# A change to a kernel

A Trainium2 kernel in raw Bass. Each change is traced through the code before it is run; then its result is given, and at the end why.

## The inputs

From the reference program:

~~~python
D_MODEL = 1024
BATCH = 1
SEQ = 128
DEPTH = 2
DEC_BATCH = 1
DEC_SEQ = 512
PAST_LEN = 128
GRID_W = 64
N_EVEN = (DEPTH + 1) // 2
N_ODD = DEPTH // 2
NA_HEADS = 8
NA_HEAD_DIM = 64
NA_ROWS = 8
NA_COLS = 16
MLA_HEADS = 8
MLA_Q_RANK = 384
MLA_KV_RANK = 256
MLA_NOPE_DIM = 64
MLA_ROPE_DIM = 32
MLA_V_DIM = 64
RET_HEADS = 4
RET_DK = D_MODEL // RET_HEADS
RET_DV = 2 * D_MODEL // RET_HEADS
RET_CHUNK = 128
FFN_DIM = ((8 * D_MODEL // 3 + 127) // 128) * 128
N_MOD = 9
Q_BLOCK = 128
ROPE_BASE = 10000.0
EPS = 1e-6
NA_WIDTH = NA_HEADS * NA_HEAD_DIM
MLA_OUT = MLA_HEADS * MLA_V_DIM
EVEN_IN = 3 * NA_WIDTH + MLA_Q_RANK + MLA_KV_RANK + MLA_ROPE_DIM
RET_IN = 2 * RET_HEADS * RET_DK + 3 * RET_HEADS * RET_DV
kernel_name = 'hybrid_diffusion_na_mla_retention_step'
_drawn_inputs = setup_inputs
def setup_inputs(seed: int = 0) -> dict:
    key = jax.random.key(seed)
    ks = iter(jax.random.split(key, 32))
    f32 = jnp.float32
    D = D_MODEL
    def nrm(shape, scale):
        return jax.random.normal(next(ks), shape, f32) * scale
    base_decay = jnp.log(1.0 - 2.0 ** (-5.0 - jnp.arange(RET_HEADS, dtype=f32)))
    return {
        'x_prompt': nrm((BATCH, SEQ, D), 1.0),
        'x_sample': nrm((DEC_BATCH, DEC_SEQ, D), 1.0),
        'c': nrm((DEC_BATCH, D), 1.0),
        'cache_na_k': nrm((DEC_BATCH, N_EVEN, PAST_LEN, NA_HEADS, NA_HEAD_DIM), 1.0),
        'cache_na_v': nrm((DEC_BATCH, N_EVEN, PAST_LEN, NA_HEADS, NA_HEAD_DIM), 1.0),
        'cache_mla_ckv': nrm((DEC_BATCH, N_EVEN, PAST_LEN, MLA_KV_RANK), 1.0),
        'cache_mla_krope': nrm((DEC_BATCH, N_EVEN, PAST_LEN, MLA_ROPE_DIM), 1.0),
        'state_ret': nrm((DEC_BATCH, N_ODD, 2, RET_HEADS, RET_DK, RET_DV), 0.5),
        'c_ctx': nrm((D,), 1.0),
        'norm_g': 1.0 + nrm((DEPTH, 3, D), 0.05),
        'ada_w': nrm((DEPTH, D, N_MOD * D), 0.5 * D ** -0.5),
        'ada_b': nrm((DEPTH, N_MOD * D), 0.02),
        'ffn_w13': nrm((DEPTH, 2, D, 2 * FFN_DIM), D ** -0.5),
        'ffn_w2': nrm((DEPTH, 2, FFN_DIM, D), FFN_DIM ** -0.5),
        'mix_w_in': nrm((N_EVEN, D, EVEN_IN), D ** -0.5),
        'mla_q_norm': 1.0 + nrm((N_EVEN, MLA_Q_RANK), 0.05),
        'mla_kv_norm': 1.0 + nrm((N_EVEN, MLA_KV_RANK), 0.05),
        'mla_w_uq': nrm((N_EVEN, MLA_Q_RANK, MLA_HEADS * (MLA_NOPE_DIM + MLA_ROPE_DIM)), MLA_Q_RANK ** -0.5),
        'mla_w_ukv': nrm((N_EVEN, MLA_KV_RANK, MLA_HEADS * (MLA_NOPE_DIM + MLA_V_DIM)), MLA_KV_RANK ** -0.5),
        'na_rpb': nrm((N_EVEN, NA_HEADS, 2 * NA_ROWS - 1, 2 * NA_COLS - 1), 0.05),
        'mix_w_out': nrm((N_EVEN, NA_WIDTH + MLA_OUT, D), (NA_WIDTH + MLA_OUT) ** -0.5),
        'ret_w_in': nrm((N_ODD, D, RET_IN), D ** -0.5),
        'ret_log_decay': base_decay[None, None, :] * (1.0 + nrm((N_ODD, 2, RET_HEADS), 0.1)),
        'ret_w_out': nrm((N_ODD, RET_HEADS * RET_DV, D), (RET_HEADS * RET_DV) ** -0.5),
        'final_norm_g': 1.0 + nrm((D,), 0.05),
    }
def setup_inputs(seed=0):
    import zlib
    import numpy as np
    out = dict(_drawn_inputs(seed))
    spreads = {}
    factors = {'cache_na_k': 3.336,
     'cache_mla_ckv': 6.46,
     'cache_mla_krope': 8.0,
     'mla_q_norm': 8.0,
     'na_rpb': 64.0}
    for name, (base, spread) in spreads.items():
        noise = np.random.default_rng([zlib.crc32(name.encode()), seed]).standard_normal(out[name].shape)
        drawn = base * np.exp(spread * noise) if base else spread * noise
        out[name] = __import__('jax').numpy.asarray(drawn.astype(out[name].dtype))
    for name, factor in factors.items():
        out[name] = (out[name] * factor).astype(out[name].dtype)
    return out
~~~

## The kernel

This version passes the check below. Parts that the changes do not touch are left out, as marked.

~~~python
import math
from contextlib import ExitStack
import numpy as np
import concourse.bass as bass
from concourse import mybir
D = 1024
P = 128
KD = D // P
NCTX, NLAT, PAST = 128, 512, 128
T = NCTX + NLAT
HT = T // 2
NT = T // P
GRID_W = 64
ROWS = NLAT // GRID_W
NAH, NAD, NA_ROWS, NA_COLS = 8, 64, 8, 16
MLH, QR, KVR, NOPE, ROPE, VD = 8, 384, 256, 64, 32, 64
RH, DK, DV = 4, 256, 512
# ... lines 18 to 21 left out
NMOD = 9
# ... lines 23 to 27 left out
PER = [BW // (nf * P) for nf in ROUNDS]
# ... lines 29 to 53 left out
EM_PAIR = [0, 1, 3, 2, 0] + [(e - 4) % 3 for e in range(5, 14)]
# ... lines 55 to 60 left out
NA_BIAS = {1: 0, 2: 320, 3: 320, 4: 704}
NA_BIAS_COLS = 1024
# ... lines 63 to 117 left out
    slot, after = {}, {}
    at, turn = 2 * ((FFN_AT[q] + shift) % RING), FFN_AT[NFFN] + 1
# ... lines 120 to 125 left out
        at, turn = at + halves, turn + 1
# ... lines 127 to 140 left out
    order, at = [], 0
    for hd in range(RH):
# ... lines 143 to 156 left out
def ctx_of(ap):
    return ap[:, 0:NCTX]
def lat_of(ap):
    return ap[:, NCTX:T]
# ... lines 161 to 164 left out
def build(nc, a):
    fp32, f32r = mybir.dt.float32, mybir.dt.float32r
    ALU, ACT, AX = mybir.AluOpType, mybir.ActivationFunctionType, mybir.AxisListType
    ctx = ExitStack()
    with ctx:
        base = -(-nc.sbuf_base // 32) * 32
        cursor = [base]
        def place(name, cols, dt=fp32, at=None):
            off = cursor[0] if at is None else at
            t = nc.alloc_sbuf_tensor_at(name, [P, cols], dt, offset=off)
            if at is None:
                cursor[0] += -(-cols // 8) * 32
            return t[:, :]
# ... lines 178 to 183 left out
        h_at = cursor[0]
# ... lines 185 to 194 left out
        ident = place("ident", P)
# ... lines 196 to 212 left out
        acol = place("acol", 24).rearrange("p (m s) -> p m s", s=3)
        gate = place("gate", 16).rearrange("p (m s) -> p m s", s=2)
# ... lines 215 to 223 stand in the diff
        lgd = place("lgd", 8)
        lgn = place("lgn", 8)
# ... lines 226 to 228 left out
        g2f = place("g2", 6 * 2 * T, f32r)
        g2 = g2f.rearrange("p (k s t) -> p k s t", k=6, s=2)
# ... lines 231 to 274 left out
        pt = over("pt", 5 * NLAT, end).rearrange("p (k q) -> p k q", k=5)
# ... lines 276 to 279 left out
        sb3 = place("sb3", T, at=g_at + 7 * T * 4)
        sbs = [sb01[:, 0, :], sb01[:, 1, :], sb2, sb3]
        qb = place("qb", MLH * T, at=e_h).rearrange("p (k t) -> p k t", k=MLH)
# ... lines 283 to 285 left out
        kb = [kb0[:, h, :] if h < 3 else kb3[:, h - 3, :] for h in range(MLH)]
# ... lines 287 to 289 left out
        ckv2 = h2f[:, 3 * 2 * T:3 * 2 * T + 4 * (PAST + T)].rearrange("p (k s t) -> p k s t", k=2, s=2)
        na_at = em_at + (3 * T + 2 * (PAST + T)) * 4
        va_ctx = place("va_ctx", NLAT, at=na_at)
        bias23 = place("bias23", 2 * NA_BIAS_COLS, at=h_at + (3 * 2 * T + 4 * (PAST + T)) * 4)
        bias = [bias0, bias1, bias23[:, 0:NA_BIAS_COLS], bias23[:, NA_BIAS_COLS:2 * NA_BIAS_COLS]]
        va_tail = place("va_tail", NLAT, at=na_at + NLAT * 4)
# ... lines 296 to 302 stand in the diff
        el[0] = e_h
        rg = over("rg", 2 * NT * DV, e_end).rearrange("p (s t c) -> p s t c", s=2, t=NT)
# ... lines 305 to 317 left out
        ps = ctx.enter_context(nc.psum_tensor("ps", [P, 8, 512], fp32))
        def pair(i, half=HT):
            return bank2(i)[:, 512 - half:512 + half]
# ... lines 321 to 325 left out
        def sem(name):
            names[name] = ctx.enter_context(nc.semaphore(name))
            return names[name]
        wt_load = [sem(f"wt_load{i}") for i in range(RING)]
        wt_hi, wt_lo = sem("wt_hi"), sem("wt_lo")
        wt_free = sem("wt_free")
# ... lines 332 to 363 left out
        esq_done, est_mm = sem("esq_done"), sem("est_mm")
        e_var, e_pow, e_diag, e_rb = sem("e_var"), sem("e_pow"), sem("e_diag"), sem("e_rb")
# ... lines 366 to 371 stand in the diff
        mp_mm = sem("mp_mm")
        kb_rope, q_rope, mq_ev, mk_ev = sem("kb_rope"), sem("q_rope"), sem("mq_ev"), sem("mk_ev")
# ... lines 374 to 399 left out
        def done(n):
            return n + RING + 1
# ... lines 402 to 448 left out
        def keys_of(b, na):
            return P if b == 0 else NA_WINDOW[b][1] + PAST if na else T
        def score_bank(g):
            return ps[:, g % 4, :] if g < NU else bank2(g % 2)
        def buffer_of(g):
            return g % 4 if g < NU else g % 3
        def turned(g):
# ... lines 456 to 470 stand in the diff
        NSTEP = len(STEPS)
        Y_ORDER = sorted(((t, max(i for i, st in enumerate(STEPS) if st[0] == t)) for t in range(NT)),
# ... lines 473 to 475 left out
        def _(sp):
# ... lines 477 to 488 left out
            for i, (kind, n) in enumerate(ORDER):
# ... lines 490 to 500 left out
                if kind == "w":
                    cols = block_cols(n)
# ... lines 503 to 513 left out
        def _(pool):
# ... lines 515 to 605 left out
            for h in range(NAH):
                if h == 2:
                    pool.wait_ge(wt_free, done(EM_AT + 17))
# ... lines 609 to 614 left out
                if h >= 4:
                    pool.wait_ge(s_neg, 10 * ((h - 4) // 2) + 8)
                pool.wait_ge(rows_ld[h % 2], 16 * (h // 2 + 1))
                r3 = rows[:, h % 2, :].rearrange("p (n r) -> p n r", r=ROWS)
                for b, n0, n1, m0 in ((1, 8, 32, 0), (2, 0, 32, 24), (4, 0, 24, 56)):
                    n = n1 - n0
                    dst = bias[h % 4][:, NA_BIAS[b]:NA_BIAS[b] + n * ROWS].rearrange("p (n r) -> p n r", r=ROWS)
                    ins = pool.tensor_tensor(dst, r3[:, n0:n1, :],
                                             colmask[:, m0:m0 + n].rearrange("p (n o) -> p n o", o=1)
                                             .to_broadcast([P, n, ROWS]), ALU.add)
# ... lines 625 to 631 stand in the diff
            norm_pow(3)
            ffn_conditions(2)
            norm_pow(4)
            pool.wait_ge(r_ld, 48)
            for hd in range(RH):
                pool.wait_ge(r_tab, 4 * hd + 2)
                for s in range(2):
                    pool.tensor_tensor(rtab[:, s, :], rtab[:, s, :], rcon[:, 2 + s, :], ALU.mult).then_inc(r_tabm, 1)
# ... lines 640 to 684 left out
        def _(act):
# ... lines 686 to 691 left out
            def split_in(q, n):
                loaded(act, "w", n)
                wait_slot(act, q, ("block", n))
                cols = block_cols(n)
# ... lines 696 to 713 left out
            def norm_sq(k, nn, ready, h=None):
# ... lines 715 to 724 left out
                dst, src = tmp_q[:, sq_slot(k), :], (x_cols if nn < 2 else x)[:, k, :]
                if h is not None:
                    dst, src = half_of(dst, h), half_of(src, h)
# ... lines 728 to 930 left out
            for e in range(13):
# ... lines 932 to 934 left out
                src = pair(EM_PAIR[e])
# ... lines 936 to 941 left out
                if 0 <= j < 5:
# ... lines 943 to 945 left out
                    src = cqr[:, j, :] if j < 3 else ckvr[:, j - 3, PAST:]
# ... lines 947 to 960 left out
            def latent_hi(j):
# ... lines 962 to 965 left out
                else:
                    act.activation(ckv2[:, j - 3, 0, :], ckvr[:, j - 3, :], ACT.Copy).then_inc(c_hi, 1)
            split(n0 + 16 + LEAD, (n0 + 16 + LEAD) % RING)
            act.wait_ge(wt_free, done(n0 + 14))
# ... lines 970 to 972 left out
            act.wait_ge(wt_free, done(n0 + 15))
            latent_hi(2)
            act.wait_ge(wt_free, done(n0 + 16))
            latent_hi(3)
            latent_hi(4)
            def exp_unit(g, na):
                h, b = UNITS[g]
                act.wait_ge(s_neg, g + 1)
                nk, c = keys_of(b, na), buffer_of(g)
                if na and b:
                    act.activation(sbs[c][:, 0:nk], sbs[c][:, 0:nk], ACT.Exp, bias=negmax[:, c:c + 1],
                                   scale=-1.0, accum_out=rsum[:, c:c + 1]).then_inc(s_exp, 1)
                else:
# ... lines 986 to 1010 stand in the diff
            act.wait_ge(em_kr, 1)
            for t in (0, 1, 2, 4):
                act.wait_ge(v_mm, t + 1)
                if t == 2:
                    act.activation(va_na[6][64:128], ps[64:128, V_BANK[t], :], ACT.Copy)
                if t == 4:
                    act.activation(va_na[7][0:64], ps[0:64, V_BANK[t], :], ACT.Copy)
                act.activation(va_ctx if t == 0 else va_na[V_OF[t]], ps[:, V_BANK[t], :], ACT.Copy
                               ).then_inc(v_ev, 1)
            act.wait_ge(v_ev, 4)
# ... lines 1021 to 1032 stand in the diff
            act.wait_ge(out_done, 16 * 6)
            act.wait_ge(c_lo, 5)
            for h in range(MLH):
                act.dma_start(kb[h][64:96, 0:PAST], a["cache_kr"]).then_inc(em_ld4, 16)
            split(n0 + 22 + LEAD, (n0 + 22 + LEAD) % RING)
            for t in range(6):
                if t < 5:
                    act.wait_ge(vb_mm, t + 1)
                else:
                    act.wait_ge(wt_free, done(n0 + 22))
                act.activation(va[:, t, :], ps[:, 2 + t, :], ACT.Copy).then_inc(vb_ev, 1)
            for p in range(4):
                n = n0 + 23 + p
# ... lines 1046 to 1066 stand in the diff
                    split(n + LEAD, (n + LEAD) % RING)
                if j >= 1:
# ... lines 1069 to 1082 left out
            act.dma_start(lgd, a["decay"].rearrange("(o c) -> o c", o=1).to_broadcast([P, 8])).then_inc(r_ld, 16)
# ... lines 1084 to 1111 left out
            for hd in range(RH):
                H = HEADS[hd]
# ... lines 1114 to 1119 left out
                for s in range(2):
                    for u in range(4):
                        lead((H.gb if s else H.gf) + u)
                        for t in RET_KT[u] if s == 0 else ():
                            act.wait_ge(r_kt, NT * hd + t + 1)
                            for d in range(2):
                                ins = act.activation(rkt[:, d, t, :], ps[:, H.ring[t % 3], 0:DK], ACT.Copy,
                                                     scale=kdec[:, d * RH + hd:d * RH + hd + 1])
# ... lines 1128 to 1132 left out
                for i in range(NSTEP):
# ... lines 1134 to 1140 left out
                    act.activation(ron[:, g % 2, :], ps[:, 3 - i % 2, :], ACT.Identity,
                                   bias=hst[:, g % 2, 3:4], scale=hst[:, g % 2, 2:3]).then_inc(r_on, 1)
# ... lines 1143 to 1162 left out
        def _(dve):
            steps = [0]
            def link(ins):
                steps[0] += 1
                ins.then_inc(dve_step, 1)
                dve.wait_ge(dve_step, steps[0])
# ... lines 1169 to 1633 left out
            def latent_lo(j):
                dve.wait_ge(c_hi, j + 1)
                if j < 3:
                    dve.tensor_tensor(ctx_of(cq2[:, j, 1, :]), ctx_of(cqr[:, j, :]),
                                      ctx_of(cq2[:, j, 0, :]).bitcast(fp32), ALU.subtract)
                    dve.tensor_tensor(by_rows(lat_of(cq2[:, j, 1, :])), by_columns(lat_of(cqr[:, j, :])),
                                      by_rows(lat_of(cq2[:, j, 0, :])).bitcast(fp32), ALU.subtract).then_inc(c_lo, 1)
                else:
                    dve.tensor_tensor(ckv2[:, j - 3, 1, :], ckvr[:, j - 3, :], ckv2[:, j - 3, 0, :].bitcast(fp32),
                                      ALU.subtract).then_inc(c_lo, 1)
# ... lines 1644 to 1648 left out
            def scores(g, na):
                h, b = UNITS[g]
                dve.wait_ge(s_mm, g + 1)
                c = buffer_of(g)
                nm = negmax[:, c:c + 1]
                src = score_bank(g)
                if na and b:
                    dve.wait_ge(bias_rdy, h + 1)
                    if g >= 4:
                        dve.wait_ge(t_mm, g - 3)
                    nk, at = keys_of(b, na), NA_BIAS[b]
                    dve.tensor_tensor_reduce(sbs[c][:, 0:nk], src[:, 0:nk], bias[h % 4][:, at:at + nk], -1.0, -NEG,
                                             ALU.add, ALU.min, nm).then_inc(s_neg, 1)
# ... lines 1662 to 1670 stand in the diff
                dve.wait_ge(s_exp, g + 1)
                c = buffer_of(g)
# ... lines 1673 to 1702 stand in the diff
                dve.wait_ge(wt_free, done(n0 + 18 + j))
                for m in (2 * j, 2 * j + 1):
# ... lines 1705 to 1708 left out
            for h in range(MLH):
                dve.tensor_copy(lat_of(kb[h][64:96, PAST:]), rope_mla[0:32])
                dve.tensor_copy(ctx_of(kb[h][64:96, PAST:]), rope_mla[32:64, 0:P]).then_inc(kb_rope, 1)
            dve.wait_ge(rope_ld, 16)
            for p in range(4):
                split(n0 + 23 + p + LEAD)
                for hh in range(2):
                    h = 2 * p + hh
                    dve.wait_ge(mp_mm, h + 1)
                    pq = pair((3 * p + hh) % 4)
                    if h:
# ... lines 1720 to 1736 stand in the diff
            split(RET_AT + 1 + LEAD)
            dve.wait_ge(r_ld, 48)
            link(dve.tensor_scalar(lgn, lgd, -1.0, None, ALU.mult))
            dve.tensor_tensor(lgn, lgn, lgd, ALU.min).then_inc(r_lg, 1)
            def rotate(dst, e, scaled, count, pr):
# ... lines 1742 to 1749 left out
                src = lat_of(pair(pr)).rearrange("p (r c) -> p r c", c=GRID_W)
# ... lines 1751 to 1770 left out
            for hd in range(RH):
                H = HEADS[hd]
# ... lines 1773 to 1775 left out
                for u in range(4):
                    split(H.gf + u + LEAD)
                    for t in RET_AT_TILES[u]:
                        dve.wait_ge(r_at, NT * hd + t + 1)
                        for s in range(2):
                            ins = dve.tensor_tensor(rat[:, s, t, :], ps[:, H.ring[(NT + t) % 3], 0:P], rtab[:, s, :],
# ... lines 1782 to 1793 left out
                for i, (t, s, reads, makes) in enumerate(STEPS):
# ... lines 1795 to 1802 left out
                    if makes:
# ... lines 1804 to 1809 left out
                        else:
# ... lines 1811 to 1814 left out
                            dve.scalar_tensor_tensor(rst[:, s, :], rst[:, s, :], cdec[:, c:c + 1], uu,
                                                     ALU.mult, ALU.add).then_inc(r_supd, 1)
# ... lines 1817 to 1821 left out
                for e in range(3):
                    if hd + 1 < RH:
                        query_key(hd + 1, e)
                    if e < 1:
                        for c in rest:
                            add_directions(c)
                        dve.wait_ge(r_ych, hd + 1)
                        dve.tensor_tensor(g2[:, 0:4, 1, 0:NCTX], ps[:, 0, :].rearrange("p (j t) -> p j t", j=4),
                                          g2[:, 0:4, 0, 0:NCTX].bitcast(fp32), ALU.subtract).then_inc(r_ycl, 1)
                for j in range(4):
                    dve.wait_ge(o_hi, 8 + 4 * hd + j + 1)
                    dve.tensor_tensor(lat_of(g2[:, j, 1, :]), ps[:, 4 + j, :],
                                      lat_of(g2[:, j, 0, :]).bitcast(fp32), ALU.subtract).then_inc(o_lo, 1)
                if hd + 1 < RH:
                    query_key(hd + 1, 3)
                if hd == RH - 1:
                    last_projection(5, None, H.out, mod[:, NMOD + 5], RET_X + 8 * hd, 1, 2)
                    break
                for j in range(4):
                    n = H.out + j
                    split(n + LEAD)
                    dve.wait_ge(wt_free, done(n))
# ... lines 1844 to 1847 left out
        def _(pe):
            def have(n, i=None):
                pe.wait_ge(wt_lo, n + 1 if i is None else i * RING + (n + 1))
            def ch_tile(n, pr, rhs, cols=P, kts=KD, base=0, width=HT, start_wait=None, free=True):
# ... lines 1852 to 2095 left out
            def tok_tiles(n_first, blocks, src, ktot, tiles, bank_of, wait_of, ones_tile=tok_tile, after=None,
# ... lines 2097 to 2114 left out
            def score_mm(g):
                h, b = UNITS[g]
                pe.wait_ge(s_exp, g - 1)
# ... lines 2118 to 2129 stand in the diff
                    pe.wait_ge(s_neg if UNITS[g - 4][1] else s_exp, g - 2)
                rows_of = [slice(64 * v, 64 * v + 64) for v in range(2)]
                lhs = [tok_tile(qa[h // 2][r], b) for r in rows_of]
                keys = [ka[r, h // 2, :] for r in rows_of]
                if b:
# ... lines 2135 to 2138 left out
                    for v in range(2):
                        pe.matmul(score_bank(g + v)[:, nw:nw + PAST], lhs[v], keys[v][:, 0:PAST],
                                  start=True, stop=True).then_inc(s_mm, 1)
                else:
                    for v in range(2):
                        pe.matmul(score_bank(g + v)[:, 0:P], lhs[v], ctx_of(keys[v][:, PAST:]),
                                  start=True, stop=True).then_inc(s_mm, 1)
            def weight_mm(g, na):
                h, b = UNITS[g]
                pe.wait_ge(s_p, g + 1)
                if na and g >= 2:
                    pe.wait_ge(t_ev, g - 1)
                elif not na:
                    pe.wait_ge(t_ev, g)
                src = sbs[buffer_of(g)]
                at = [0] if b == 0 else [c[0] for c in NA_CHUNKS[b]] if na else [kt * P for kt in range(5)]
# ... lines 2155 to 2171 stand in the diff
                else:
                    tiles = [va[:, kt, :] for kt in range(5)]
                last = len(tiles) - 1
                for kt, tile in enumerate(tiles):
                    for v in range(2):
                        out = ps[64 * v:64 * v + 64, 6, (b - 1) * P:b * P] if b else ps[64 * v:64 * v + 64, 7, 0:P]
                        mm = pe.matmul(out, tile[:, (h + v) * 64:(h + v) * 64 + 64], pt[:, kt, pt_cols(g + v)],
                                       start=(kt == 0), stop=(kt == last))
                        if kt == last:
                            mm.then_inc(pv_mm, 1)
            def attend_pairs():
                pe.wait_ge(v_ev, 2)
                pair_scores(2)
                for g in range(0, NU, 2):
                    if g + 4 < NU:
                        pair_scores(g + 4)
# ... lines 2188 to 2219 stand in the diff
                    pe.wait_ge(c_n, 5)
            def first_scores(u):
# ... lines 2222 to 2230 left out
            def out_proj(n, xb, lag, lo, pairs=None, before_last_pair=None):
                for j in range(4):
                    have(n + j)
                    for v in range(2):
# ... lines 2235 to 2240 left out
                        mm = ch_tile(n + j, pr, of_g, kts=4, base=v * 4 * P, free=False, start_wait=(
# ... lines 2242 to 2278 left out
            for p in range(4):
                n = n0 + 23 + p
                have(n)
                for c in range(3 * p, 3 * p + 3):
# ... lines 2283 to 2286 left out
                    if c >= 4:
                        pp, kind = divmod(c - 4, 3)
                        if kind < 2:
                            pe.wait_ge(mq_ev, 2 * pp + kind + 1)
                            pe.wait_ge(q_rope, 2 * pp + kind + 1)
                        else:
                            pe.wait_ge(mk_ev, 2 * pp + 2)
                    if c % 3 < 2:
                        ch_tile(n, c % 4, lambda k, ri: cq2[:, k, ri, :], kts=3, base=c % 3 * 3 * P, free=False
# ... lines 2296 to 2307 stand in the diff
            have(HEADS[0].qk + 2)
            halves([HEADS[0].qk + e for e in range(3)], HEADS[0].pairs[0:3], 4)
            have(HEADS[0].qk + 3)
            ch_tile(HEADS[0].qk + 3, HEADS[0].pairs[3], of_h)
            for hd in range(RH):
                H = HEADS[hd]
# ... lines 2314 to 2319 left out
                def transposed_keys(t):
# ... lines 2321 to 2325 left out
                    for d in range(2):
                        mm = pe.matmul(ps[:, H.ring[t % 3], d * P:(d + 1) * P], tok_tile(rk[:, d, :], t),
                                       ident, is_transpose=True, start=True, stop=True)
# ... lines 2329 to 2429 left out
def stream_blocks(w):
    out = np.zeros((NBLOCKS, P, BW), np.float32)
    at = [0]
    def put(*parts):
        c = 0
        for part in parts:
            k, _, cols = part.shape
# ... lines 2437 to 2461 left out
    na = NAH * NAD
# ... lines 2463 to 2482 left out
    nk, nv = RH * DK, RH * DV
# ... lines 2484 to 2498 left out
def shape_constants():
    f = np.float32
    base = f(10000.0)
    cols, rows = np.arange(NLAT) // ROWS, np.arange(NLAT) % ROWS
    c = {"ident": np.eye(P, dtype=f), "ones": np.ones((P, P), f), "mhalf": np.full((P, 16), -0.5, f)}
    def angles(p, half):
        inv = base ** (-np.arange(half, dtype=f) / f(half))
        return (p.astype(f)[None, :] * inv[:, None]).astype(f)
    ang = np.concatenate([np.tile(angles(p, ROPE // 4), (2, 1)) for p in (rows, cols)])
    sign = np.where(np.arange(ROPE) & (ROPE // 4), 1, -1).astype(f)[:, None]
    t = np.zeros((P, NLAT), f)
# ... lines 2510 to 2516 stand in the diff
        cols = slice(at, at + len(p))
        r[:64, 0, cols] = r[64:, 0, cols] = np.cos(g)
        r[:64, 1, cols] = np.sin(g)
        r[64:, 1, cols] = -np.sin(g)
    r[:, 2:] = r[:, :2] * f(DK ** -0.5)
    c["rope_ret"] = r.reshape(P, -1)
    q = (np.arange(P) // ROWS)[:, None]
# ... lines 2524 to 2596 left out
~~~

## The check

Each version is built for the chip and then run in the instruction-level simulator with its race detector on. The run must end, and the outputs must be finite and agree with the reference within bounds. A version can fail by a data race, a semaphore race, a deadlock, NaN or inf, wrong values, a read of memory that it has not written, or a refusal by the build. The simulator fills memory that was never written with NaN and refuses most reads of bytes that still belong to an earlier tile.

## Change 1, to the kernel above

~~~diff
--- before.py
+++ after.py
@@ -215,9 +215,9 @@
         nvar = place("nvar", 16)
         nrs = place("nrs", 16)
         mhalf = place("mhalf", 16)
-        negmax = place("negmax", 4)
-        rsum = place("rsum", 4)
-        rinv = place("rinv", 4)
+        negmax = place("negmax", 8)
+        rsum = place("rsum", 8)
+        rinv = place("rinv", 8)
         bnst = place("bnst", 2 * 8).rearrange("p (a c) -> p a c", a=2)
         bnmv = place("bnmv", 2 * 2).rearrange("p (a c) -> p a c", a=2)
         hst = place("hst", 2 * 4).rearrange("p (a c) -> p a c", a=2)
@@ -296,7 +296,7 @@
         assert na_at + 2 * NLAT * 4 <= end
         va_na = [pt[:, 3, :], va_tail, va_e[:, 0, :], va_e[:, 1, :], pt[:, 4, :], rope_tmp, va_e[:, 2, :], va_e[:, 3, :]]
         va = place("va", 6 * NLAT, at=h_at + (3 * 2 * T + 4 * (PAST + T)) * 4).rearrange("p (t c) -> p t c", t=6)
-        pt_ctx = place("pt_ctx", P, at=h_at + (3 * 2 * T + 4 * (PAST + T) + 6 * NLAT) * 4)
+        pt_ctx = place("pt_ctx", 2 * P, at=h_at + (3 * 2 * T + 4 * (PAST + T) + 6 * NLAT) * 4)
         el[0] = g_at
         rv = over("rv", NT * DV, e_at).rearrange("p (t c) -> p t c", t=NT)
         rkt = over("rkt", 2 * NT * DK, e_at).rearrange("p (s t c) -> p s t c", s=2, t=NT)
@@ -366,6 +366,8 @@
         c_n, c_hi, c_lo = sem("c_n"), sem("c_hi"), sem("c_lo")
         s_mm, s_neg, s_exp, s_p = sem("s_mm"), sem("s_neg"), sem("s_exp"), sem("s_p")
         t_mm, t_ev, pv_mm = sem("t_mm"), sem("t_ev"), sem("pv_mm")
+        cx_mm, cx_neg, cx_exp, cx_p = sem("cx_mm"), sem("cx_neg"), sem("cx_exp"), sem("cx_p")
+        cx_t, cx_ev, cx_pv = sem("cx_t"), sem("cx_ev"), sem("cx_pv")
         o_hi, o_lo = sem("o_hi"), sem("o_lo")
         rows_ld = [sem("rows_ld0"), sem("rows_ld1")]
         bias_rdy, pad_done = sem("bias_rdy"), sem("pad_done")
@@ -456,15 +458,12 @@
             return ps[:, 4 + g % 2, :] if g < NU else bank2(2)
         UNITS = [(2 * p + v, b) for p in range(NAH // 2) for b in (1, 2, 3, 4, 0) for v in range(2)]
         NU = len(UNITS)
-        UNITS += [(2 * p + v, b) for p in range(MLH // 2) for b in (1, 2, 3, 4, 0) for v in range(2)]
+        UNITS += [(2 * p + v, b) for p in range(MLH // 2) for b in (1, 2, 3, 4) for v in range(2)]
+        NL = len(UNITS) - NU
         def pt_cols(g):
-            i = g % 4 if g < NU else (g - NU) % 10 % 4
-            return slice(i * P, (i + 1) * P)
-        def pt_user(g):
-            if g <= NU + 3:
-                return g - 4 if g < NU else NU - 1
-            i = (g - NU) % 10
-            return g - 1 if i > 8 else g - 4 if i > 3 else g - 6
+            return slice(g % 4 * P, (g % 4 + 1) * P)
+        def cx_cols(p):
+            return slice(4 + 2 * (p % 2), 6 + 2 * (p % 2))
         STEPS = [(0, 0, False, True), (0, 1, False, True)]
         for c in range(4):
             STEPS += [(1 + c, 0, True, c < 3), (4 - c, 1, True, c < 3)]
@@ -625,7 +624,7 @@
                 ins.then_inc(bias_rdy, 1)
             pool.wait_ge(em_kr, 1)
             pool.dma_start(rope_mla[64:128], a["rope_rows"]).then_inc(rope_ld, 16)
-            pool.wait_ge(s_mm, 2 * NU)
+            pool.wait_ge(s_mm, NU + NL)
             row_load(crow)
             norm_pow(2)
             ffn_conditions(1)
@@ -986,25 +985,32 @@
                     if g >= 4:
                         act.wait_ge(t_mm, g - 3 if na else g - 2)
                     act.activation(sbs[c][:, 0:nk], score_bank(g)[:, 0:nk], ACT.Exp, bias=negmax[:, c:c + 1],
-                                   scale=1.0 if na else (NOPE + ROPE) ** -0.5,
-                                   accum_out=rsum[:, c:c + 1]).then_inc(s_exp, 1)
+                                   scale=1.0, accum_out=rsum[:, c:c + 1]).then_inc(s_exp, 1)
             def pt_evac(g, na):
                 h, b = UNITS[g]
                 act.wait_ge(t_mm, g + 1)
                 if g >= 4:
-                    act.wait_ge(pv_mm, pt_user(g) + 1)
-                if b == 0:
-                    act.activation(pt[:, 0, pt_cols(g)] if na else pt_ctx, turned(g)[:, 0:P], ACT.Copy
-                                   ).then_inc(t_ev, 1)
-                else:
-                    n = 3 if na else 5
-                    act.activation(pt[:, 0:n, pt_cols(g)],
-                                   turned(g)[:, 0:n * P].rearrange("p (k q) -> p k q", k=n), ACT.Copy).then_inc(t_ev, 1)
-            def o_part(p, base):
-                act.wait_ge(pv_mm, 10 * (base + p) + 10)
-                if base and p == 0:
-                    act.wait_ge(wt_free, done(n0 + 21))
-                act.activation(lat_of(g2[:, p, 0, :]), ps[:, 6, :], ACT.Copy)
+                    act.wait_ge(pv_mm, NU if NU <= g < NU + 4 else g - 3)
+                n = 1 if b == 0 else 3 if na else 5
+                act.activation(pt[:, 0:n, pt_cols(g)],
+                               turned(g)[:, 0:n * P].rearrange("p (k q) -> p k q", k=n), ACT.Copy).then_inc(t_ev, 1)
+            def ctx_exp(p):
+                act.wait_ge(cx_neg, p + 1)
+                if p:
+                    act.wait_ge(cx_t, p)
+                for v in range(2):
+                    c = 4 + 2 * (p % 2) + v
+                    ins = act.activation(sb3[:, v * P:(v + 1) * P], ps[:, 7, (1 + v) * P:(2 + v) * P], ACT.Exp,
+                                         bias=negmax[:, c:c + 1], scale=1.0, accum_out=rsum[:, c:c + 1])
+                ins.then_inc(cx_exp, 1)
+            def ctx_evac(p):
+                act.wait_ge(cx_t, p + 1)
+                if p:
+                    act.wait_ge(cx_pv, p)
+                act.activation(pt_ctx, ps[:, 5, P:3 * P], ACT.Copy).then_inc(cx_ev, 1)
+            def o_lat(p, cols=slice(0, NLAT)):
+                act.activation(lat_of(g2[:, p, 0, :])[:, cols], ps[:, 6, cols], ACT.Copy).then_inc(o_hi, 1)
+            def o_ctx(p):
                 act.activation(ctx_of(g2[:, p, 0, :]), ps[:, 7, 0:P], ACT.Copy).then_inc(o_hi, 1)
             exp_unit(0, True)
             exp_unit(1, True)
@@ -1021,12 +1027,19 @@
             act.dma_start(a["new_v"], va_ctx).then_inc(out_done, 16)
             for g in range(2, NU):
                 exp_unit(g, True)
-                if g % 10 == 4 and g > 4:
-                    o_part(g // 10 - 1, 0)
                 pt_evac(g - 2, True)
+                if g % 10 == 3 and g > 3:
+                    act.wait_ge(pv_mm, g - 3)
+                    o_ctx(g // 10 - 1)
+                if g % 10 == 2 and g > 2:
+                    act.wait_ge(pv_mm, g - 4)
+                    o_lat(g // 10 - 1)
             pt_evac(NU - 2, True)
             pt_evac(NU - 1, True)
-            o_part(3, 0)
+            act.wait_ge(pv_mm, NU - 2)
+            o_lat(3)
+            act.wait_ge(pv_mm, NU)
+            o_ctx(3)
             for m in range(4):
                 split(n0 + 18 + m + LEAD, (n0 + 18 + m + LEAD) % RING)
             act.wait_ge(em_ld4, 32)
@@ -1046,21 +1059,42 @@
                 split(n + LEAD, (n + LEAD) % RING)
                 for hh in range(2):
                     act.wait_ge(mp_mm, 2 * p + hh + 1)
-                    act.activation(qb[0:NOPE, 2 * p + hh, :], pair((3 * p + hh) % 4)[0:NOPE], ACT.Copy
-                                   ).then_inc(mq_ev, 1)
+                    act.activation(qb[0:NOPE, 2 * p + hh, :], pair((3 * p + hh) % 4)[0:NOPE], ACT.Copy,
+                                   scale=(NOPE + ROPE) ** -0.5).then_inc(mq_ev, 1)
+                    if p == 3:
+                        exp_unit(NU + hh, False)
                 act.wait_ge(wt_free, done(n))
                 for hh in range(2):
+                    if p == 3 and hh:
+                        pt_evac(NU, False)
+                        exp_unit(NU + 2, False)
                     act.activation(kb[2 * p + hh][0:NOPE, :],
                                    pair((3 * p + 2) % 4, (PAST + T) // 2)[NOPE * hh:NOPE * hh + NOPE], ACT.Copy
                                    ).then_inc(mk_ev, 1)
-            for g in range(NU, 2 * NU):
-                exp_unit(g, False)
-                if g > NU:
-                    pt_evac(g - 1, False)
-                    if g % 10 == 1 and g > NU + 1:
-                        o_part((g - NU) // 10 - 1, 4)
-            pt_evac(2 * NU - 1, False)
-            o_part(3, 4)
+            for l in range(2, NL):
+                p, i = divmod(l, 8)
+                if l > 2:
+                    exp_unit(NU + l, False)
+                pt_evac(NU + l - 1, False)
+                if i == 3:
+                    ctx_exp(p)
+                if i == 6:
+                    ctx_evac(p)
+                if i == 0:
+                    if p == 1:
+                        act.wait_ge(wt_free, done(n0 + 21))
+                    act.wait_ge(cx_pv, p)
+                    o_ctx(p - 1)
+                if i == 1:
+                    act.wait_ge(pv_mm, NU + l - 1)
+                    o_lat(p - 1)
+            act.wait_ge(cx_pv, 4)
+            o_ctx(3)
+            act.wait_ge(pv_mm, NU + NL - 2)
+            o_lat(3, slice(0, 3 * P))
+            pt_evac(NU + NL - 1, False)
+            act.wait_ge(pv_mm, NU + NL)
+            o_lat(3, slice(3 * P, NLAT))
             for j in range(4):
                 n = n0 + 27 + j
                 if j < 3:
@@ -1662,9 +1696,7 @@
                 elif na:
                     dve.tensor_reduce(nm, src[:, 0:P], AX.X, ALU.max, negate=True).then_inc(s_neg, 1)
                 else:
-                    nk = keys_of(b, na)
-                    link(dve.tensor_reduce(nm, src[:, 0:nk], AX.X, ALU.max, negate=True))
-                    dve.tensor_scalar(nm, nm, (NOPE + ROPE) ** -0.5, None, ALU.mult).then_inc(s_neg, 1)
+                    dve.tensor_reduce(nm, src[:, 0:keys_of(b, na)], AX.X, ALU.max, negate=True).then_inc(s_neg, 1)
             def normalise(g):
                 h, b = UNITS[g]
                 nk = keys_of(b, g < NU)
@@ -1673,30 +1705,52 @@
                 link(dve.reciprocal(rinv[:, c:c + 1], rsum[:, c:c + 1]))
                 dve.tensor_scalar(sbs[c][:, 0:nk], sbs[c][:, 0:nk], rinv[:, c:c + 1], None, ALU.mult
                                   ).then_inc(s_p, 1)
-            def o_part(p, base):
-                dve.wait_ge(o_hi, base + p + 1)
-                dve.tensor_tensor(lat_of(g2[:, p, 1, :]), ps[:, 6, :],
-                                  lat_of(g2[:, p, 0, :]).bitcast(fp32), ALU.subtract)
-                dve.tensor_tensor(ctx_of(g2[:, p, 1, :]), ps[:, 7, 0:P],
-                                  ctx_of(g2[:, p, 0, :]).bitcast(fp32), ALU.subtract).then_inc(o_lo, 1)
+            def ctx_scores(p):
+                dve.wait_ge(cx_mm, p + 1)
+                dve.tensor_reduce(negmax[:, cx_cols(p)], ps[:, 7, P:3 * P].rearrange("p (v k) -> p v k", v=2), AX.X,
+                                  ALU.max, negate=True).then_inc(cx_neg, 1)
+            def ctx_normalise(p):
+                dve.wait_ge(cx_exp, p + 1)
+                c = cx_cols(p)
+                link(dve.reciprocal(rinv[:, c], rsum[:, c]))
+                both = sb3[:, 0:2 * P].rearrange("p (v k) -> p v k", v=2)
+                dve.tensor_tensor(both, both, rinv[:, c].rearrange("p (v o) -> p v o", o=1).to_broadcast([P, 2, P]),
+                                  ALU.mult).then_inc(cx_p, 1)
+            def o_lat(p, cols=slice(0, NLAT)):
+                return dve.tensor_tensor(lat_of(g2[:, p, 1, :])[:, cols], ps[:, 6, cols],
+                                         lat_of(g2[:, p, 0, :])[:, cols].bitcast(fp32), ALU.subtract)
+            def o_ctx(p):
+                return dve.tensor_tensor(ctx_of(g2[:, p, 1, :]), ps[:, 7, 0:P],
+                                         ctx_of(g2[:, p, 0, :]).bitcast(fp32), ALU.subtract)
             scores(0, True)
             scores(1, True)
             latent_lo(3)
             latent_lo(4)
             dve.wait_ge(em_kr, 1)
+            normalise(0)
+            normalise(1)
             for t in (3, 5):
                 if t == 3:
                     dve.wait_ge(v_mm, t + 1)
                 else:
                     dve.wait_ge(wt_free, done(n0 + 17))
                 dve.tensor_copy(va_na[V_OF[t]], ps[:, V_BANK[t], :]).then_inc(v_odd, 1)
-            for g in range(NU):
+            scores(2, True)
+            scores(3, True)
+            for g in range(2, NU):
                 if g + 2 < NU:
                     scores(g + 2, True)
+                if g % 10 == 4 and g > 4:
+                    dve.wait_ge(o_hi, 2 * (g // 10 - 1) + 2)
+                    o_ctx(g // 10 - 1).then_inc(o_lo, 1)
                 normalise(g)
-                if g % 10 == 3 and g > 3:
-                    o_part(g // 10 - 1, 0)
-            o_part(3, 0)
+                if g % 10 == 2 and g > 2:
+                    dve.wait_ge(o_hi, 2 * (g // 10 - 1) + 1)
+                    o_lat(g // 10 - 1)
+            dve.wait_ge(o_hi, 7)
+            o_lat(3)
+            dve.wait_ge(o_hi, 8)
+            o_ctx(3).then_inc(o_lo, 1)
             dve.wait_ge(ada_ev, 6)
             for j in range(4):
                 split(n0 + 18 + j + LEAD)
@@ -1720,17 +1774,32 @@
                         dve.wait_ge(q_rope, h)
                     dve.tensor_tensor(rope_tmp[64:96], lat_of(pq[96:128]), rope_mla[96:128], ALU.mult)
                     link(dve.tensor_tensor(lat_of(qb[64:96, h, :]), lat_of(pq[64:96]), rope_mla[64:96], ALU.mult))
-                    dve.tensor_copy(ctx_of(qb[64:96, h, :]), ctx_of(pq[64:96]))
+                    dve.tensor_scalar(ctx_of(qb[64:96, h, :]), ctx_of(pq[64:96]), (NOPE + ROPE) ** -0.5, None, ALU.mult)
                     dve.tensor_tensor(lat_of(qb[64:96, h, :]), lat_of(qb[64:96, h, :]), rope_tmp[64:96], ALU.add
                                       ).then_inc(q_rope, 1)
-            scores(NU, False)
-            for g in range(NU, 2 * NU):
-                if g + 1 < 2 * NU:
-                    scores(g + 1, False)
-                normalise(g)
-                if g % 10 == 1 and g > NU + 1:
-                    o_part((g - NU) // 10 - 1, 4)
-            o_part(3, 4)
+                    if p == 3:
+                        scores(NU + hh, False)
+            for l in range(NL):
+                p, i = divmod(l, 8)
+                if 1 < l + 1 < NL:
+                    scores(NU + l + 1, False)
+                normalise(NU + l)
+                if i == 2:
+                    ctx_scores(p)
+                if i == 4:
+                    ctx_normalise(p)
+                if i == 0 and p:
+                    dve.wait_ge(o_hi, 8 + 2 * p - 1)
+                    o_ctx(p - 1)
+                if i == 1 and p:
+                    dve.wait_ge(o_hi, 8 + 2 * p)
+                    o_lat(p - 1).then_inc(o_lo, 1)
+            dve.wait_ge(o_hi, 15)
+            o_ctx(3)
+            dve.wait_ge(o_hi, 16)
+            o_lat(3, slice(0, 3 * P))
+            dve.wait_ge(o_hi, 17)
+            o_lat(3, slice(3 * P, NLAT)).then_inc(o_lo, 1)
             last_projection(2, n0, n0 + 27, mod[:, 5], EM_X + 8, 0, 2)
             ffn(1, 0, 2)
             ffn(2, 1, 0)
@@ -2118,12 +2187,8 @@
                 lhs = tok_tile(qb[0:NOPE + ROPE, h, :], b)
                 k = kb[h][0:NOPE + ROPE, :]
                 sc_out = score_bank(g)
-                if b == 0:
-                    mm = pe.matmul(sc_out[:, 0:P], lhs, ctx_of(k[:, PAST:]), start=True, stop=True)
-                else:
-                    pe.matmul(sc_out[:, 0:NLAT], lhs, lat_of(k[:, PAST:]), start=True, stop=True)
-                    mm = pe.matmul(sc_out[:, NLAT:T], lhs, k[:, 0:PAST], start=True, stop=True)
-                mm.then_inc(s_mm, 1)
+                pe.matmul(sc_out[:, 0:NLAT], lhs, lat_of(k[:, PAST:]), start=True, stop=True)
+                pe.matmul(sc_out[:, NLAT:T], lhs, k[:, 0:PAST], start=True, stop=True).then_inc(s_mm, 1)
             def pair_scores(g):
                 h, b = UNITS[g]
                 if g >= 4:
@@ -2155,17 +2220,33 @@
                 for kt, c in enumerate(at):
                     mm = pe.transpose(turned(g)[:, kt * P:(kt + 1) * P], src[:, c:c + P], ident)
                 mm.then_inc(t_mm, 1)
-            def ctx_value(g):
-                h, b = UNITS[g]
-                pe.wait_ge(t_ev, g + 1)
-                r0 = 64 * (h % 2)
-                pe.matmul(ps[r0:r0 + 64, 7, 0:P], va[:, 5, h * 64:h * 64 + 64], pt_ctx, start=True, stop=True
-                          ).then_inc(pv_mm, 1)
+            def ctx_score_mm(p):
+                if p:
+                    pe.wait_ge(cx_exp, p)
+                for v in range(2):
+                    mm = pe.matmul(ps[:, 7, (1 + v) * P:(2 + v) * P], ctx_of(qb[0:NOPE + ROPE, 2 * p + v, :]),
+                                   ctx_of(kb[2 * p + v][0:NOPE + ROPE, PAST:]), start=True, stop=True)
+                mm.then_inc(cx_mm, 1)
+            def ctx_weight_mm(p):
+                pe.wait_ge(cx_p, p + 1)
+                if p:
+                    pe.wait_ge(cx_ev, p)
+                for v in range(2):
+                    mm = pe.transpose(ps[:, 5, (1 + v) * P:(2 + v) * P], sb3[:, v * P:(v + 1) * P], ident)
+                mm.then_inc(cx_t, 1)
+            def ctx_value_mm(p):
+                pe.wait_ge(cx_ev, p + 1)
+                if p:
+                    pe.wait_ge(o_lo, 4 + p)
+                for v in range(2):
+                    mm = pe.matmul(ps[64 * v:64 * v + 64, 7, 0:P], va[:, 5, (2 * p + v) * 64:(2 * p + v) * 64 + 64],
+                                   pt_ctx[:, v * P:(v + 1) * P], start=True, stop=True)
+                mm.then_inc(cx_pv, 1)
             def pair_values(g, na):
                 h, b = UNITS[g]
                 pe.wait_ge(t_ev, g + 2)
                 if b == 1 and g >= 10:
-                    pe.wait_ge(o_lo, g // 10)
+                    pe.wait_ge(o_lo, g // 10 if na else 4 + (g - NU) // 8)
                 if na:
                     keys = NA_CHUNKS[b] if b else [(0, None)]
                     tiles = [va_na[tile] if b else va_ctx for _, tile in keys]
@@ -2188,32 +2269,39 @@
                     if g == 0:
                         pe.wait_ge(v_ev, 3)
                         pe.wait_ge(v_odd, 1)
+                    if g % 10 == 4:
+                        pair_values(g - 4, True)
                     weight_mm(g, True)
                     weight_mm(g + 1, True)
                     if g == 2:
                         pe.wait_ge(v_ev, 4)
                         pe.wait_ge(v_odd, 2)
-                    if g:
+                    if g and g % 10 != 2:
                         pair_values(g - 2, True)
                 pair_values(NU - 2, True)
-            def attend(g0, g1):
-                pe.wait_ge(mq_ev, MLH - 1)
-                pe.wait_ge(q_rope, MLH - 1)
-                score_mm(g0 + 1)
-                pe.wait_ge(mq_ev, MLH)
-                pe.wait_ge(q_rope, MLH)
-                pe.wait_ge(mk_ev, MLH)
-                for g in range(g0, g1):
-                    if g + 2 < g1:
+            def latent_attention():
+                for l in range(NL):
+                    g = NU + l
+                    p, i = divmod(l, 8)
+                    if l + 2 < NL:
                         score_mm(g + 2)
+                    if l == 0:
+                        pe.wait_ge(mq_ev, MLH)
+                        pe.wait_ge(q_rope, MLH)
+                    elif i in (0, 4, 6):
+                        pair_values(g - 2, False)
+                    elif i == 2:
+                        if p == 0:
+                            pe.wait_ge(mk_ev, MLH)
+                        ctx_score_mm(p)
+                    elif i == 3:
+                        pair_values(g - 3, False)
+                    elif i == 5:
+                        ctx_weight_mm(p)
+                    elif i == 7:
+                        ctx_value_mm(p)
                     weight_mm(g, False)
-                    if g - 1 < g0:
-                        continue
-                    if UNITS[g - 1][1] == 0:
-                        ctx_value(g - 1)
-                    elif (g - NU) % 2 == 0:
-                        pair_values(g - 2, False)
-                ctx_value(g1 - 1)
+                pair_values(NU + NL - 2, False)
             def v_wait(t):
                 pe.wait_ge(em_ev, 12 if t < 2 else 13)
                 if V_BANK[t] >= 6:
@@ -2296,12 +2384,16 @@
                                 ).then_inc(mp_mm, 1)
                     else:
                         ch_tile(n, c % 4, lambda k, ri: ckv2[:, k, ri, :], kts=2, base=6 * P, width=(PAST + T) // 2)
-                    if c == 10:
+                    if c == 9:
                         pe.wait_ge(mk_ev, 6)
                         pe.wait_ge(kb_rope, MLH)
                         pe.wait_ge(em_ld4, 32 + 16 * MLH)
                         score_mm(NU)
-            attend(NU, 2 * NU)
+                    if c == 10:
+                        pe.wait_ge(mq_ev, MLH - 1)
+                        pe.wait_ge(q_rope, MLH - 1)
+                        score_mm(NU + 1)
+            latent_attention()
             last_out_proj(n0 + 27, EM_X + 8, 4, 2)
             ffn(1, 2)
             ffn(2, 3)
@@ -2510,7 +2602,8 @@
     t[64:96] = np.cos(ang)
     t[96:128] = sign * np.sin(ang)
     c["rope_mla"] = t
-    c["rope_rows"] = t[64:].reshape(64, GRID_W, ROWS).transpose(0, 2, 1).reshape(64, NLAT)
+    c["rope_rows"] = t[64:].reshape(64, GRID_W, ROWS).transpose(0, 2, 1).reshape(64, NLAT) * f(
+        (NOPE + ROPE) ** -0.5)
     r = np.zeros((P, 4, 72), f)
     for at, p in ((0, np.arange(ROWS)), (8, np.arange(GRID_W))):
         g = angles(p, DK // 4)
~~~

### Trace

1. The hunks in order.
- `negmax`, `rsum`, `rinv` go from 4 to 8 columns; columns 4..7 serve context units.
- `pt_ctx` goes from P to 2P columns.
- Seven semaphores `cx_*` are added.
- `UNITS` drops b=0 from the latent (MLA) half: NU=40, NL=32. `pt_user` goes and `cx_cols` comes.
- The Pool wait becomes `s_mm >= NU + NL`.
- ACT: `o_part` is split into `o_lat` and `o_ctx`, each incrementing `o_hi`. `ctx_exp` and `ctx_evac` use `sb3`, bank 7 and bank 5. The loops are reordered and the MLA scale moves into `qb`.
- DVE: the same splits, `ctx_scores`, `ctx_normalise`, and new `o_hi` thresholds.
- PE: `ctx_score_mm`, `ctx_weight_mm`, `ctx_value_mm`, `latent_attention`, and an earlier `score_mm(NU)`/`score_mm(NU+1)`.
- Host: `rope_rows` is scaled by (NOPE+ROPE)**-0.5.

2. Small space and counts. Each stat buffer holds 8 columns, and `place` rounds to 8 columns (32 bytes), so 4 and 8 cost the same 32 bytes. `pt_ctx` grows by 512 bytes at a fixed address; its upper neighbour is in lines left out. `s_mm` gets 40 in the first part and 32 in the second, 72 in all, which equals `NU + NL`.

3. Scaling. `qb[0:NOPE]` is scaled by ACT. The latent rope rows use `rope_mla[64:128]`, loaded from the scaled `rope_rows`. The context rope rows use `tensor_scalar` with the same factor. All score terms therefore carry one factor, and `exp` with scale 1.0 and an unscaled negated maximum agrees. The arithmetic closes.

4. Start of latent attention: can it deadlock? PE after c=9 issues `score_mm(40)` into banks 0,1; c=8 used that pair and `mk_ev >= 6` frees it. After c=10, `score_mm(41)` goes into banks 2,3, freed by `mq_ev >= 7` and `q_rope >= 7`. ACT does `exp_unit(40)` after mq_ev 7, and DVE supplies `scores(40)` after q_rope 7. ACT then runs `exp_unit(41)` after mq_ev 8, with DVE's `scores(41)` after q_rope 8. PE finishes c=11, and l=0 issues `score_mm(42)` (needs s_exp 41) and `weight_mm(40)` (needs s_p 41, from `normalise(40)`). ACT's `pt_evac(40)` gets t_mm 41. `exp_unit(42)` needs DVE `scores(42)` at l=1, after `normalise(41)`, whose s_exp 42 is present. Every wait has an earlier producer.

5. Value order in the latent part. `pair_values` runs at l=3 (units 0,1), 4 (2,3), 6 (4,5), 8 (6,7), 11 (8,9), 12, and so on, with the last pair after the loop. Each unit gets one value product. `pt_evac(44)` waits pv_mm >= 41, which l=3 supplies. In the middle, l=11 waits `o_lo >= 5`, given by DVE's `o_lat(0)` at l=9. This holds.

6. First attention. At g=12 ACT copies bank 6 (o_hi 1) with pv_mm >= 8. At g=13 it copies bank 7 (o_hi 2) with pv_mm >= 10, which `pair_values(8)` at PE g=10 supplies. DVE waits 1 at g=12 and 2 at g=14, then increments o_lo. PE's `pair_values(10)` at g=14 waits o_lo 1. DVE's prior `scores(16)` needs t_mm 13, given by `weight_mm(12)`. No cycle, and the last trip gives o_hi 7 and 8.

7. `sb3` is at `g_at + 7*T*4`. If g_at is the start of `g2`, that is `g2[:,3,1,:]`, read by the first output projection. Could `ctx_exp(0)` at l=3 overwrite it, since the `done(n0 + 21)` wait comes only at l=8? ACT waited earlier at t=5 of the `va` loop on `wt_free >= done(n0 + 22)`, a later PE block, so the overwrite comes after.

8. Bank 5. At l=6 ACT runs `pt_evac(45)` and then `ctx_evac(0)`, which reads bank 5 columns P:3P. PE's `weight_mm(46)` waits s_p 47 and t_ev 46. ACT reaches t_ev 46 before `ctx_evac`, and s_p 47 follows from `exp_unit(46)`, also before it. PE may then transpose chunk 4 into bank 5 columns 0:P during ACT's read. Neither wait covers `cx_ev`. The Trainium skill's PSUM page says TensorE writing and ScalarE reading one bank and quadrant at once collide even at disjoint columns. This is a possible conflict, dependent on timing.

9. Bank 6 at the end. DVE's `o_lat(3, slice(0, 3*P))` reads after o_hi 16. PE's last `pair_values(70)` waits only t_ev 72, from ACT's `pt_evac(71)`, and writes columns 3P:4P of bank 6. ACT's own copy is ordered by its queue; DVE's read is not. A second possible bank conflict.

10. Bank 7. `ctx_score_mm(1)` at l=10 follows `weight_mm(49)`, which needed s_p 50. DVE issued `o_ctx(0)` at l=8, before `normalise(49)`, and VectorE's queue is strict FIFO. That read is ordered.

11. `o_hi` totals against later users. Old code: `o_part` incremented `o_hi` once per p, 4 + 4 = 8 in all. New first part: `o_lat` and `o_ctx` per p, 8. New latent part: p=0,1,2 give 6, then `o_ctx(3)`, `o_lat(3, 0:3P)`, `o_lat(3, 3P:)` give 3, so 9. The total is 17, and the new waits 15, 16, 17 agree.

12. Is there a later wait on `o_hi`? In the retention part DVE has the untouched line `dve.wait_ge(o_hi, 8 + 4 * hd + j + 1)`, followed by a subtract reading `ps[:, 4 + j, :]` and `lat_of(g2[:, j, 0, :])`. The diff changes neither this threshold nor any clear of `o_hi`. For hd=0, j=0..3 the thresholds are 9..12; for hd=1, 13..16; for hd=2, j=0, 17. All are already met by the 17 left from attention. For hd=3, j=3 the threshold is 24, where the true count would be 17+16=33.

13. Could another wait order it? The printed DVE wait just before is `r_ych >= hd + 1`, which guards the context columns `g2[:, 0:4, 0, 0:NCTX]` from bank 0. The latent columns from banks 4..7 had only `o_hi`. The ACT producer lines are left out, but the old base of 8 matches the old total exactly, so they add one per j on top. DVE may now read bank 4+j and `g2[:, j, 0, lat]` while PE or ACT still writes them. `o_lo` stays at 4+4=8, so its own users keep their base; the early subtract raises it too soon as well.

14. Ranking. The bank 5 and bank 6 overlaps come earlier in the run but are possible only. The stale `o_hi` base removes the ordering in every retention head on every schedule. No deadlock or build refusal shows in the printed lines. All three faults are unordered accesses, so the race detector is expected to report a data race.

Verdict before the run: it fails with a data race (chance of passing: 4 in 100).

### Result

The version failed with a data race.

~~~text
PsumBankConflict: PSUM bank conflict (core 0): Activation READ(ps) and the earlier PE WRITE(ps) both use PSUM bank 5, partitions 0-31, and nothing orders them: the earlier instruction is PE instruction #4638 and engine Activation is only synchronized with PE instructions through #4634.
Prior Instruction I-20900 :  PE Matmult out=[dt.float32@ps_set+2816:[[4096, 128], [1, 128]]] in=[dt.float32@ident_56_set:[[128, 128], [1, 128]], dt.float32@sb3_125_set+128:[[640, 128], [1, 128]]] start_tensor_calc=True stop_tensor_calc=True is_transpose=True tile_size=(128, 128) tile_position=(0, 0)  update:S[cx_t]++1
Current Instruction I-3876 : ACT Activation wait:S[pv_mm]>=41 out=[dt.float32@pt_121_set:[[2560, 128], [512, 5], [1, 128]]] in=[dt.float32@ps_set+2048:[[4096, 128], [1, 640]], 0, 1, 0] func=ActivationFunctionType.Copy  update:S[t_ev]++1
~~~

## Trying a fix

The ACT line waits `pv_mm` >= 41, so it is `pt_evac(44)`: its 640 columns cover bank 4 and columns 0:P of bank 5. The PE line updates `cx_t`: it is the second transpose of `ctx_weight_mm(0)`, bank 5 columns 2P:3P. `t_mm` 45 orders ACT after `weight_mm(44)`, #4634; two matmuls of `score_mm(47)` and two transposes lead to #4638. The added call at l=5 precedes the `t_ev` 45 wait inside `weight_mm(45)`. PE needs that wait before the call; moving the call behind `weight_mm(45)` would only expose `pt_evac(45)`. Step 8 saw the reverse pair: `weight_mm(46)` needs `cx_ev`. Steps 9 and 12 name two more unordered accesses: the last `pair_values` against DVE's bank 6 read, and the `o_hi` base, now 17.

~~~diff
--- before.py
+++ after.py
@@ -1798,5 +1798,5 @@
             o_ctx(3)
             dve.wait_ge(o_hi, 16)
-            o_lat(3, slice(0, 3 * P))
+            o_lat(3, slice(0, 3 * P)).then_inc(cx_p, 1)
             dve.wait_ge(o_hi, 17)
             o_lat(3, slice(3 * P, NLAT)).then_inc(o_lo, 1)
@@ -1899,5 +1899,5 @@
                                           g2[:, 0:4, 0, 0:NCTX].bitcast(fp32), ALU.subtract).then_inc(r_ycl, 1)
                 for j in range(4):
-                    dve.wait_ge(o_hi, 8 + 4 * hd + j + 1)
+                    dve.wait_ge(o_hi, 17 + 4 * hd + j + 1)
                     dve.tensor_tensor(lat_of(g2[:, j, 1, :]), ps[:, 4 + j, :],
                                       lat_of(g2[:, j, 0, :]).bitcast(fp32), ALU.subtract).then_inc(o_lo, 1)
@@ -2298,8 +2298,12 @@
                         pair_values(g - 3, False)
                     elif i == 5:
+                        pe.wait_ge(t_ev, g)
                         ctx_weight_mm(p)
                     elif i == 7:
                         ctx_value_mm(p)
+                    if i == 6:
+                        pe.wait_ge(cx_ev, p + 1)
                     weight_mm(g, False)
+                pe.wait_ge(cx_p, 5)
                 pair_values(NU + NL - 2, False)
             def v_wait(t):
~~~

`t_ev` 45 puts `pt_evac(44)` before the context transposes, and `cx_ev` puts `ctx_evac` before the next bank 5 write. The fifth `cx_p` follows the four that PE counted and orders DVE's bank 6 read before the last product. Each producer stands earlier in its queue and needs nothing behind the new wait, so no deadlock is expected. Retention waits become 18 to 33. The remaining risk is a left-out wait on `o_hi` that still assumes 8. Chance of passing: 77 in 100.

The patched version passed the check.

The pass bears out the bank 5 cause and shows that no left-out `o_hi` wait stopped the run; the patched version was not run on a chip. The patch cures the fault and keeps the change: PE now waits for evacuations around the context transposes, and for DVE before the last value pair. The `cx_ev` wait inside `ctx_value_mm` is now redundant; the one inside `ctx_weight_mm` was so already, behind the wait of the previous `ctx_value_mm`. No run tested the `cx_ev`, `cx_p` or `o_hi` part alone.

## Why change 1 failed

The Trainium skill's PSUM page gives the rule: accesses by two engines to one bank and quadrant must be ordered, even at disjoint columns. Before the change the transposes of `weight_mm` and their evacuations took turns through `t_mm` and `t_ev`, in both directions. The new transposes entered the same bank without the second direction: DVE gives `cx_p` 1 at l=4, which follows `normalise(44)` and so `exp_unit(44)`, but no evacuation of unit 44. A chip would be harmed if the accesses overlap: the PSUM page measures `PSUM_COLLISION` and wrong reads.

The trace in hindsight. Step 8 found the shared bank 5, but paired `ctx_evac(0)` with `weight_mm(46)`. The reported pair comes one trip earlier. Step 8's pair is also unordered in the code; the patched version orders both.

Step 4 is false in "`scores(42)` at l=1, after `normalise(41)`": at l=1 the loop runs `scores(42)` first, then `normalise(41)`. Its no-deadlock conclusion is unaffected.

Step 9's missing order on bank 6 is real by the code; the patched version makes PE wait for DVE's read through `cx_p`. Steps 11 to 13 hold on the count (8+9=17), and the patched version changes the base to 17. The failing run reached neither. Step 13, and with it the base of 17 in the patch, rested on left-out ACT producers, step 7 on a guess about `g_at`.

Step 14 discounted the bank overlaps as "possible only". The check reports a pair that nothing orders, so a missing order was enough, and the earliest such pair ended the run.

To carry over. When new accesses are put in PSUM columns that a multi-bank tile leaves unused, list every read and write of each bank and quadrant that they touch, and check that every two accesses from different engines are ordered, directly or through another engine. When a shared counter gains increments, recount every later threshold on it.
